# A change to a kernel

A Trainium2 kernel in Tile. Each change is traced through the code before it is run; then its result is given, and at the end why.

## The inputs

From the reference program:

~~~python
D_MODEL = 1024
BATCH = 1
SEQ = 1024
DEPTH = 1
DEC_BATCH = 1
DEC_SEQ = 64
PAST_LEN = 512
CHUNK = 64
Q_BLOCK = 128
D_MIX = D_MODEL
D_ATTN = D_MIX // 2
D_SSM = D_MIX - D_ATTN
N_HEADS = 8
QK_NOPE = 64
QK_ROPE = 32
V_DIM = D_ATTN // N_HEADS
KV_LORA = 256
Q_LORA = 768
ROPE_THETA = 10000.0
SSM_GROUP = 16
N_SSM_GROUPS = D_SSM // SSM_GROUP
SSM_STATE = 64
D_FF = 4 * D_MODEL
D_IN = Q_LORA + KV_LORA + QK_ROPE + D_SSM
SPLITS = (Q_LORA, Q_LORA + KV_LORA, Q_LORA + KV_LORA + QK_ROPE)
SOFTMAX_SCALE = (QK_NOPE + QK_ROPE) ** -0.5
EPS = 1e-6
NEG_INF = -1e30
kernel_name = "hybrid_mla_s5_streaming_step"
_first_inputs = setup_inputs
_narrow_inputs = setup_inputs
~~~

The reference program's inputs, by name, type and shape:

~~~text
x_prompt: float32 [1, 1024, 1024]
x_sample: float32 [1, 64, 1024]
cache_kv_latent: float32 [1, 1, 512, 256]
cache_k_rope: float32 [1, 1, 512, 32]
state_ssm_re: float32 [1, 1, 32, 64]
state_ssm_im: float32 [1, 1, 32, 64]
g_mix: float32 [1, 1024]
w_in: float32 [1, 1024, 1568]
g_q_a: float32 [1, 768]
w_q_up: float32 [1, 768, 768]
g_kv_a: float32 [1, 256]
w_kv_up: float32 [1, 256, 1024]
a_re: float32 [1, 32, 64]
a_im: float32 [1, 32, 64]
log_step: float32 [1, 32]
b_re: float32 [1, 32, 64, 16]
b_im: float32 [1, 32, 64, 16]
c_re: float32 [1, 32, 16, 64]
c_im: float32 [1, 32, 16, 64]
d_skip: float32 [1, 512]
w_glu: float32 [1, 512, 512]
g_attn_out: float32 [1, 512]
g_ssm_out: float32 [1, 512]
w_out: float32 [1, 1024, 1024]
g_mlp: float32 [1, 1024]
w_up: float32 [1, 1024, 4096]
w_down: float32 [1, 4096, 1024]
g_final: float32 [1024]
~~~

## The kernel

This version passes the check below. Parts that the changes do not touch are left out, as marked.

~~~python
import math
from contextlib import ExitStack
import numpy as np
import concourse.bass as bass
import concourse.tile as tile
from concourse import mybir
from concourse._compat import with_exitstack
F32 = mybir.dt.float32
F32R = mybir.dt.float32r
I32 = mybir.dt.int32
AF = mybir.ActivationFunctionType
ALU = mybir.AluOpType
PSUM = bass.MemoryType.PSUM
NT = 1088
NP = 1024
# ... lines 16 to 18 left out
EPS = 1e-6
# ... lines 20 to 23 left out
def tile_hybrid_step(ctx: ExitStack, tc: tile.TileContext, I: dict, O: dict):
    nc = tc.nc
    act, dve, pool, pe = nc.scalar, nc.vector, nc.gpsimd, nc.tensor
    const = ctx.enter_context(tc.tile_pool(name="const", bufs=1))
# ... lines 28 to 30 left out
    def pg(shape, name, dt=F32):
        return pages.tile(shape, dt, tag="pg", name=name)
    ps1 = psum
    def psb(name):
        return ps1.tile([128, 512], F32, tag="b", name=name)
    def psa(name):
        return ps1.tile([128, 2, 512], F32, tag="a", name=name, bufs=2)
    def lo_sub(eng, out, src, hi):
        eng.tensor_tensor(out, src, hi, op=ALU.subtract)
    def f(ap):
        return ap.bitcast(F32)
    ident = const.tile([128, 128], F32, name="ident")
# ... lines 43 to 45 left out
    g_at, g_ss, g_ml, g_fi = gains[:, 16:20], gains[:, 20:24], gains[:, 24:32], gains[:, 32:40]
    ones = const.tile([128, 1], F32, name="ones")
    pool.memset(ones, 1.0)
    hpi = const.tile([128, 1], F32, name="hpi")
    act.activation(hpi, ones, AF.Copy, scale=math.pi / 2)
# ... lines 51 to 57 left out
    def col_sums(ps, sq, c0, n, base=0):
        for i, m in tok_tiles(c0, n):
            pe.matmul(ps[:m, i:i + 1], lhsT=sq[:, 128 * i - base:128 * i - base + m], rhs=ones, start=True, stop=True)
    def rsqrt_col(out, ps, dim, tmp, pre=None, eps=EPS):
        v, t = tmp
        if pre is None:
            dve.tensor_scalar(v, ps, 1.0 / dim, eps, op0=ALU.mult, op1=ALU.add)
        else:
            dve.scalar_tensor_tensor(v, ps, 1.0 / dim, pre, op0=ALU.mult, op1=ALU.mult)
            dve.tensor_scalar(v, v, EPS, None, op0=ALU.add)
        act.activation(out, v, AF.Sqrt)
        dve.reciprocal(out, out)
        dve.tensor_tensor(t, out, out, op=ALU.mult)
        dve.scalar_tensor_tensor(t, t, -0.5, v, op0=ALU.mult, op1=ALU.mult)
        dve.scalar_tensor_tensor(out, t, 1.5, out, op0=ALU.add, op1=ALU.mult)
    def rows_from(dst, col, c0, n, name):
        ps = psb(name)
# ... lines 75 to 88 left out
    ph1t = pt_.enter_context(tc.tile_pool(name="ph1t", bufs=1))
    ps_ = ExitStack()
    phs = ps_.enter_context(tc.tile_pool(name="phs", bufs=1, side="right"))
    def st(shape, name, dt=F32):
        return ph1.tile(shape, dt, tag="st", name=name, bufs=4)
    def raw1(shape, name):
        return ph1.tile(shape, F32, tag="raw", name=name, bufs=2)
    def load_split(src, ncol, name, he="a", le="d"):
# ... lines 97 to 116 left out
    def wu_load(half, k):
        wr = st([128, 4, 272], f"wur{half}{k}")
# ... lines 119 to 128 left out
        c0 = 16 * half
# ... lines 130 to 151 left out
    def cq_evac(mt, ci, ps):
        c0, n = CH[ci]
# ... lines 154 to 156 left out
        else:
            s_ = ph1t.tile([128, 384], F32, name=f"sqq{mt}_{ci}", tag="sqt", bufs=2)
# ... lines 159 to 169 left out
    NF = 4
    first = [a1[:, 0], a1[:, 1]] + [psb(f"pu{i}") for i in range(2, NF)]
# ... lines 172 to 174 left out
    def square(kt):
# ... lines 176 to 178 left out
        else:
            sq = st([128, NT], f"sq{kt}")
# ... lines 181 to 183 left out
    for kt in range(8):
# ... lines 185 to 192 left out
        if kt == 0:
            w = ph1.tile([128, 2, 1024], F32R, tag="w", name="wa0", bufs=NW)
            wr = raw1([128, 1024], "wa0r")
# ... lines 196 to 204 left out
        act.activation(xhk, xr, AF.Copy, scale=g_mix[:, kt:kt + 1])
# ... lines 206 to 210 left out
        for ci, (c0, n) in enumerate(CH):
# ... lines 212 to 233 left out
        rsqrt_col(rcol[q, c], psx[q, c], 1024, [t[q, c] for t in ctmp])
# ... lines 235 to 252 left out
        ps = psb(f"pu{i}")
        for kt in range(8):
# ... lines 255 to 277 left out
        dve.tensor_scalar(out, a, s1, s2, op0=o1, op1=o2)
    def stt(out, a, s, b, o1, o2):
        dve.scalar_tensor_tensor(out, a, s, b, op0=o1, op1=o2)
# ... lines 281 to 296 left out
    def round_(out, a, scale=None):
# ... lines 298 to 306 left out
    ang, kk, rr = small(), small(), small()
# ... lines 308 to 316 left out
    sn, ab, cs = small(), small(), small()
    act.activation(sn, rr, AF.Sin)
    act.activation(ab, rr, AF.Abs)
    act.activation(cs, ab, AF.Sin, bias=hpi, scale=-1.0)
# ... lines 321 to 384 left out
    def ssm_pair(p):
# ... lines 386 to 388 left out
        for table, n, (xr_, xi_), raw, ra, rb in (
                (pwr, 4, (Bb[:, 0, p], Bb[:, 1, p]), Wr, slice(0, 2), slice(1, 3)),
                (pw, 5, (c_re[:, p], c_im[:, p]), Hr, slice(0, 3, 2), slice(1, 4, 2))):
# ... lines 392 to 428 left out
        act.activation(tA, iot, AF.Copy, scale=fhp)
        act.activation(tB, iot, AF.Copy, scale=fhp, bias=MAGIC)
        stt(tA, tB, MAGIC, tA, ALU.subtract, ALU.subtract)
        stt(tA, iot, nfl[:, p:p + 1], tA, ALU.mult, ALU.add)
        act.activation(tB, tA, AF.Copy, bias=MAGIC)
# ... lines 434 to 439 left out
        for r in range(2):
            o = V[:, r, 0:272]
            wh, wl = Wh[:, 128 * r:128 * r + 128], Wl[:, 128 * r:128 * r + 128]
# ... lines 443 to 484 left out
        for _ in range(n):
# ... lines 486 to 507 left out
        for out, s_ in ((qsc, SCALE), (qsn, -SCALE)):
# ... lines 509 to 515 left out
        ps = psb(f"pv{i}")
        for kt in range(8):
# ... lines 518 to 523 left out
    def split_cq(kt):
# ... lines 525 to 527 left out
        src = cq[kt // 2][:, kt % 2]
        act.copy(cqh[kt // 2][:, kt % 2], src)
        lo_sub(pool if str(kt) in '5' else dve, cql[kt // 2][:, kt % 2], src, f(cqh[kt // 2][:, kt % 2]))
# ... lines 531 to 564 left out
    for kt in range(6):
# ... lines 566 to 573 left out
    def stats_kv():
        pskv = psb("pskv")
        for ci, (c0, n) in enumerate(CH):
            s2 = ph1t.tile([128, 384], F32, name=f"s2{ci}", tag="sqt", bufs=2)
# ... lines 578 to 586 left out
        c0, n = CH[ci]
# ... lines 588 to 633 left out
    for mt in range(6):
# ... lines 635 to 651 left out
        if mt == 4:
            rt = pg([128, 2, NT], "rot")
            rot = [rt[:, 0], rt[:, 1]]
        for ci, (c0, n) in enumerate(CH):
# ... lines 656 to 669 left out
        for c0, n in CH[::-1]:
# ... lines 671 to 687 left out
    def rotated_sample(ta):
        ps = psb("pqr1")
        for j in range(2):
            pe.transpose(ps[:64, 128 * j:128 * j + 128], ta[:, j], ident)
        X = raw1([64, 256], "qrx")
# ... lines 693 to 696 left out
        ps = psb("pqr2")
# ... lines 698 to 716 left out
    def w_kv(kt, mt):
        col = 256 * mt + 128 * kt
# ... lines 719 to 726 left out
        ps = psb(f"pkc{mt}")
        for kt in range(2):
# ... lines 729 to 738 left out
    l4i = pw[:, 1, :, 4][:, :, None].to_broadcast([128, 16, 2])
# ... lines 740 to 743 left out
    pool.tensor_tensor(ft[:, 0], ft[:, 0], ft[:, 1], op=ALU.subtract)
# ... lines 745 to 747 left out
    nc.sync.dma_start(O["fin"], fo)
    ps_.close()
    pq_ = ExitStack()
    phq = pq_.enter_context(tc.tile_pool(name="phq", bufs=1, side="right"))
# ... lines 752 to 755 left out
    nc.sync.dma_start(mraw, I["mrow"])
    act.copy(mrow, mraw)
    def rope_keys():
        for z in (kT_h, kT_l):
            pool.memset(f(z[0:32, 1]), 0.0)
        for g in range(2):
            pkr = psb(f"pkr{g}")
            for i in range(4):
                pe.transpose(pkr[:32, 128 * i:128 * i + 128], kr[:, 4 * g + i], ident)
            yield
            for r0, b in ((64, 0), (32, 1)):
                o = slice(512 * g, 512 * g + 512)
                act.copy(kT_h[r0:r0 + 32, b, o], pkr[:32])
                lo_sub(dve, kT_l[r0:r0 + 32, b, o], pkr[:32], f(kT_h[r0:r0 + 32, b, o]))
            yield
    kp, vp = [None, None], [None, None]
    def keys(mt, ci):
        c0, n = CH[ci]
        ps = psb(f"pk_{mt}_{c0}")
        for kt in range(2):
# ... lines 776 to 778 left out
        if n > m:
            act.copy(kn[0][:, mt], ps[:, m:n])
            lo_sub(dve, kn[1][:, mt], ps[:, m:n], f(kn[0][:, mt]))
    def values_new(i):
        ps = psb(f"pv{i}")
        m = 64 if i == 8 else 128
        for kt in range(2):
            c = slice(128 * i, 128 * i + m)
# ... lines 787 to 792 left out
    def split_v(v, ps):
        z = ps.rearrange("p (k c) -> p k c", k=4)
        act.copy(v[:, :, 0], z)
        lo_sub(dve, v[:, :, 1], z, f(v[:, :, 0]))
# ... lines 797 to 799 left out
    qsd = const.tile([128, 2, 4, 128], F32R, name="qsd", tag="sqc")
# ... lines 801 to 812 left out
    aS = const.tile([128, 4, 64], F32, name="aS")
    def head_rows(h):
        if h % 2 == 0:
            return slice(0, 64), 64, slice(0, 96)
        return slice(64, 128), 32, slice(0, 128)
    def load_v(src, nj, name, h, rows=128, dst=None, j0=0):
        if VHP and rows == 128 and nj == 8:
            (pool if VHP == 1 else dve).tensor_copy(dst[:rows, j0:j0 + nj, 0:64], src)
        else:
            act.copy(dst[:rows, j0:j0 + nj, 0:64], src)
        lo_sub(pool, dst[:rows, j0:j0 + nj, 64:128], src, f(dst[:rows, j0:j0 + nj, 0:64]))
    staged = {}
    NMP = 0; STP = 1; VHP = 2
    def stage(mt):
        out = []
        for src, x in ((qn, "q"), (kp, "k")):
            t = pg([128, 2, NT], f"st{x}{mt}", F32R)
            z = src[mt // 2][:, mt % 2, 0:NP]
# ... lines 831 to 834 left out
            lo_sub(dve if STP == 3 and mt > 0 else pool, t[:, 1, 0:NP], z, f(t[:, 0, 0:NP]))
            out.append(t)
        staged[mt] = out
    for j in range(2):
        for b in range(2):
            rn, c = slice(64 * b, 64 * b + 64), slice(64 * b, 64 * b + 64)
            src, o = qn[j][rn, :, NP:NT], slice(2 * j, 2 * j + 2)
            act.copy(qs[0][rn, o, c], src)
            lo_sub(pool, qs[1][rn, o, c], src, f(qs[0][rn, o, c]))
# ... lines 844 to 846 left out
    for r0 in (0, 32):
        for a in range(2):
            nc.sync.dma_start(ckr[r0:r0 + 32, a, 32 * a:32 * a + 256], I["ckr"][:, 256 * a:256 * a + 256])
    pkr = psb("pkrs")
    pe.transpose(pkr[:32, 0:128], kr[:, 8], ident)
# ... lines 852 to 858 left out
    lo_sub(dve, KR[64:96], ckr[0:32], f(KR[0:32]))
    def sample_pair(mt):
        S = psa(f"Ss{mt}")
# ... lines 862 to 871 left out
        dve.tensor_reduce(nm, Sf, axis=mybir.AxisListType.XY, op=ALU.max)
# ... lines 873 to 875 left out
        act.activation(Pt.rearrange("p (a c) -> p a c", a=2), Sf, AF.Exp, bias=nm, scale=qsc[:, 8:9],
# ... lines 877 to 881 left out
        tr = psb(f"trs{mt}")
        tn = psb(f"trn{mt}")
        for j in range(4):
            c0 = 320 * (j // 2) + 128 * (j % 2)
            pe.transpose(tr[:, 128 * j:128 * j + 128], Pt[:, c0:c0 + 128], ident)
        pe.transpose(tn[:64, 0:128], Pt[:, 256:320], ident)
        for q, j, src in ((slice(0, 128), slice(0, 4), tr.rearrange("p (j q) -> p j q", j=4)),
                          (slice(0, 64), slice(4, 5), tn[:64, None, 0:128])):
            act.copy(PT[0][q, j], src)
            lo_sub(dve, PT[1][q, j], src, f(PT[0][q, j]))
        yield
        po = psb(f"pos{mt}")
# ... lines 894 to 900 left out
        o = ph1.tile([128, 128], F32, name=f"os{mt}", tag="os", bufs=2)
        for b in range(2):
            rn = slice(64 * b, 64 * b + 64)
            act.activation(o[rn, 0:64], po[rn, 64 * b:64 * b + 64], AF.Copy, scale=rv[rn])
            stt(o[0:64, 64 * b:64 * b + 64], po[rn, 128 + 64 * b:192 + 64 * b], rv[rn], o[rn, 0:64], ALU.mult, ALU.add)
        yield
        pt = psb(f"pot{mt}")
        pe.transpose(pt[:, 0:64], o[0:64], ident[:64, :64])
# ... lines 909 to 912 left out
    def hpump():
        nonlocal h, wait
        if h < 4 and len(heads) < HN and wait <= 0:
            heads.append([sample_pair(h), 0])
            h, wait = h + 1, HW
        wait -= 1
        for g in list(heads):
# ... lines 920 to 922 left out
            try:
                next(g[0])
# ... lines 925 to 929 left out
    def direct(h):
        rn = head_rows(h)[0]
        for z, (hi, lo) in ((qn[0], (qT_h[h], qT_l[h])), (kp[0], (kT_h[:, h], kT_l[:, h]))):
            act.copy(hi[rn], z[rn, 0, 0:NP])
            lo_sub(dve if h == 0 else pool, lo[rn], z[rn, 0, 0:NP], f(hi[rn]))
    def rope_queries(h):
        _, r0, _ = head_rows(h)
# ... lines 937 to 940 left out
    def early_queries():
        pt_.close()
        phr = pr_.enter_context(tc.tile_pool(name="phr", bufs=1, side="right"))
        qT_h[0] = phr.tile([128, NP], F32R, name="qT_h0")
        qT_l[0] = phr.tile([128, NP], F32R, name="qT_l0")
        early_q.append(1)
        rope_queries(0)
        direct(0)
    pr_ = ExitStack()
    if RK == 0:
        others.append((0, rope_keys()))
# ... lines 952 to 957 left out
    vc = [pg([128, 2, 4, 2, 128], "vc0", F32R), ph1.tile([128, 2, 4, 2, 128], F32R, name="vc1", tag="w", bufs=NW)]
    if RK == 1:
        others.append((0, rope_keys()))
    for i in range(4):
        ps = psb(f"pvc{i}")
        c = slice(128 * i, 128 * i + 128)
        for kt in range(2):
# ... lines 965 to 971 left out
    if RK == 2:
        others.append((0, rope_keys()))
    nv = new_values()
    if NV == 0:
        others.append((0, nv))
    while h < 4 or heads:
# ... lines 978 to 982 left out
        elif len(heads) == 0 or NV == 1:
            next(nv, None)
# ... lines 985 to 987 left out
    while others:
        tick()
    for _ in nv:
        pass
# ... lines 992 to 994 left out
    ph2 = pb.enter_context(tc.tile_pool(name="ph2", bufs=1))
    aT = [pg([128, 2, NT], "aT0"), None]
# ... lines 997 to 1001 left out
    def p2(shape, dt, name, tag, bufs):
        if tag in early:
            return early.pop(tag)
        return ph2.tile(shape, dt, name=name, tag=tag, bufs=bufs)
# ... lines 1006 to 1011 left out
    def head_load(h):
# ... lines 1013 to 1018 left out
        for x, (hi, lo) in enumerate(((qT_h[b], qT_l[b]), (kT_h[:, b], kT_l[:, b]))):
            for j, dst in enumerate((hi, lo)):
# ... lines 1021 to 1025 left out
    def scores(h, i):
        _, _, rk = head_rows(h)
        b = h % 2
        W = 128 * (i + 1)
        S = psb(f"S{h}_{i}")[:, None, :] if i in SB else psa(f"S{h}_{i}")
        q = slice(128 * i, 128 * i + 128)
        for bank in range((W + 511) // 512):
# ... lines 1033 to 1035 left out
            last = c0 + n == W
            pe.matmul(o, lhsT=qT_h[b][rk, q], rhs=kT_h[rk, b, c0:c0 + n], start=True, stop=False)
            pe.matmul(o, lhsT=qT_h[b][rk, q], rhs=kT_l[rk, b, c0:c0 + n], start=False, stop=False)
            pe.matmul(o, lhsT=qT_l[b][rk, q], rhs=kT_h[rk, b, c0:c0 + n], start=False, stop=not last)
            if last:
# ... lines 1041 to 1043 left out
        dve.tensor_reduce(nm, Sf, axis=mybir.AxisListType.X, op=ALU.max)
        (pool if NMP and i < NMP else dve).tensor_scalar(nm, nm, qsn[:, i:i + 1], None, op0=ALU.mult)
        Pt = p2([128, NP], F32, f"P{h}_{i}", "P", 3)
        return Pt, lambda: act.activation(Pt[:, 0:W], Sf, AF.Exp, bias=nm, scale=qsc[:, i:i + 1], accum_out=rs[:, i, h:h + 1])
    def transposes(h, i, Pt, PTh, PTl):
        c = slice(128 * (i % 2), 128 * (i % 2) + 128)
        for j0 in range(0, i + 1, 4):
            nj = min(4, i + 1 - j0)
            tr = psb(f"tr{h}_{i}_{j0}")
            for j in range(nj):
                pe.transpose(tr[:, 128 * j:128 * j + 128], Pt[:, 128 * (j0 + j):128 * (j0 + j) + 128], ident)
            src = tr[:, 0:128 * nj].rearrange("p (j q) -> p j q", q=128)
            act.copy(PTh[:, j0:j0 + nj, c], src)
            lo_sub(dve, PTl[:, j0:j0 + nj, c], src, f(PTh[:, j0:j0 + nj, c]))
    def values(h, g, PTh, PTl, vh):
        po = psb(f"po{h}_{g}")
        nj = 2 * g + 2
        c = slice(0, 256)
# ... lines 1062 to 1066 left out
        kt = h // 2
        r = slice(64 * (h % 2), 64 * (h % 2) + 64)
        o = aT[kt // 2][r, kt % 2, 256 * g:256 * g + 256]
        act.copy(o, po[64:128, 0:256])
        dve.tensor_tensor(o, po[0:64, 0:256], o, op=ALU.add)
    rinv = const.tile([128, 8, 8], F32, name="rinv")
    sq_a = const.tile([128, NT], F32, name="sq_a", tag="sqc")
    def squares(kt, c0, n):
        a = aT[kt // 2][:, kt % 2, c0:c0 + n]
        if kt == 0:
            act.activation(sq_a[:, c0:c0 + n], a, AF.Square)
        else:
            t = p2([128, 512], F32, f"sa{kt}_{c0}", "ri", 2)
            act.activation(t[:, :n], a, AF.Square)
            pool.tensor_tensor(sq_a[:, c0:c0 + n], sq_a[:, c0:c0 + n], t[:, :n], op=ALU.add)
    def norm_pair(kt):
        dve.reciprocal(rinv[:, :, 2 * kt:2 * kt + 2], rs[:, 0:8, 2 * kt:2 * kt + 2])
        ri = []
        for g in range(2):
            ri.append(p2([128, 512], F32, f"ri{kt}_{g}", "ri", 2).rearrange("p (i h c) -> p i h c", i=4, h=2))
            pool.tensor_copy(ri[g], rinv[:, 4 * g:4 * g + 4, 2 * kt:2 * kt + 2][:, :, :, None].to_broadcast([128, 4, 2, 64]))
        yield
        for g in range(2):
            ps = psb(f"pri{kt}_{g}")
            for i in range(4):
                pe.transpose(ps[:, 128 * i:128 * i + 128], ri[g][:, i].rearrange("p h c -> p (h c)"), ident)
            a = aT[kt // 2][:, kt % 2, 512 * g:512 * g + 512]
# ... lines 1094 to 1096 left out
    def sample_out(j):
        act.copy(aT[j][:, :, 1024:1088], aS[:, 2 * j:2 * j + 2])
# ... lines 1099 to 1106 left out
    def glu_load():
        for j in range(2):
            h_, l_ = pg([128, 2, NT], f"yh{j}", F32R), pg([128, 2, NT], f"yl{j}", F32R)
            for k in range(2):
                act.copy(h_[:, k], yT[j][:, k])
                lo_sub(pool, l_[:, k], yT[j][:, k], f(h_[:, k]))
                yield
            w = pg([128, 2, 1024], f"wg{j}", F32R)
            split_w(p2([128, NP], F32, f"wgr{j}", "P", 3), w, I["w_glu"][j], "a", "p")
            glu_in.append((h_, l_, w))
            yield
    def back(n):
        h, i, Pt = pend.pop(0)
        if i % 2 == 0:
            k = ORD.index(i) // 2 % 2
            PTs[h, i // 2] = [pg([128, 8, 256], f"PT{x}{h}_{i}", F32R) if k else
                              p2([128, NBS[0], 256], F32R, f"PT{x}{h}_{i}", f"PT{x}", 1) for x in "hl"]
# ... lines 1124 to 1126 left out
        ready.append((h, i))
    def flush():
        for g in list(later):
            try:
                next(g)
            except StopIteration:
                later.remove(g)
        while ready:
            h, i = ready.pop(0)
            if i % 2 == 1:
                values(h, i // 2, *PTs.pop((h, i // 2)), vhs[h])
            if h % 2 == 1 and i == ORD[7]:
                later.append(norm_pair(h // 2))
    ready, later = [], []
    GS, GM = 48, 1
    for n, (h, i) in enumerate(items):
# ... lines 1143 to 1147 left out
        if (h, ip) == (4, 0):
            aT[1] = pg([128, 2, NT], "aT1")
# ... lines 1150 to 1152 left out
        if n > GS and n % GM == 0:
            next(gl, None)
        Pt, ex = scores(h, i)
        pend.append((h, i, Pt))
# ... lines 1157 to 1160 left out
    while pend:
        flush()
        back(0)
    while ready or later:
        flush()
    pb.close()
    pr_.close()
    pq_.close()
    pc = ExitStack()
    ph3 = pc.enter_context(tc.tile_pool(name="ph3", bufs=1))
    def rq(shape, name, dt=F32):
        return ph3.tile(shape, dt, name=name, tag="rq", bufs=6)
    def t384(name):
        return rq([128, 512], name)
    def wr8(shape, name, dt=F32):
        return ph3.tile(shape, dt, name=name, tag="wr", bufs=2)
    def wo4(shape, name, dt=F32):
        return ph3.tile(shape, dt, name=name, tag="wo", bufs=6)
    def load3(src, name, kind, he="a", le="p"):
        w = pg([128, 2, 1024], name, F32R) if kind == "p" else wr8([128, 2, 1024], name, F32R)
        split_w(wo4([128, 1024], name + "r"), w, src, he, le)
        return w
    cth = [ph3.tile([128, 9], F32, name=f"cth{j}") for j in range(3)]
    sq_s = rq([128, NT], "sq_s")
    def col_rsqrt(ps, dim, eps=EPS):
        for m, c in ((128, slice(0, 8)), (64, slice(8, 9))):
            rsqrt_col(cth[0][:m, c], ps[:m, c], dim, [t[:m, c] for t in cth[1:]], eps=eps)
    def glu(mt):
        w = glu_in[mt // 2][2]
        for ci, (c0, n) in enumerate(CH):
            ps = psb(f"pg{mt}_{ci}")
            for kt in range(4):
                col = 512 * (mt % 2) + 128 * kt
                lh, ll = w[:, 0, col:col + 128], w[:, 1, col:col + 128]
# ... lines 1195 to 1198 left out
            sg = t384(f"sg{mt}_{ci}")
            act.activation(sg[:, :n], ps[:, :n], AF.Tanh, scale=0.5)
            y_ = yT[mt // 2][:, mt % 2, c0:c0 + n]
            stt(y_, sg[:, :n], 1.0, y_, ALU.add, ALU.mult)
            if mt == 0:
                act.activation(sq_s[:, c0:c0 + n], y_, AF.Square)
            else:
                s_ = t384(f"ss{mt}_{ci}")
                act.activation(s_[:, :n], y_, AF.Square)
                pool.tensor_tensor(sq_s[:, c0:c0 + n], sq_s[:, c0:c0 + n], s_[:, :n], op=ALU.add)
    NHE = dict(pra='2', prs='x')
    NLE = dict(pra='012', prs='13')
    def normed(src, gain, rows, hi, lo, name):
        for ci, (c0, n) in enumerate(CH):
            rows_from(rows[:, c0:c0 + n], cth[0], c0, n, f"{name}{ci}")
            yield
        for ci, (c0, n) in enumerate(CH):
            for kt in range(4):
                z = src[kt // 2][:, kt % 2, c0:c0 + n]
                stt(z, z, gain[:, kt:kt + 1], rows[:, c0:c0 + n], ALU.mult, ALU.mult)
                hh_ = hi[kt // 2][:, kt % 2, c0:c0 + n]
                if str(kt) in NHE[name]:
                    dve.tensor_copy(hh_, z)
                else:
                    act.copy(hh_, z)
                lo_sub(pool if str(kt) in NLE[name] else dve, lo[kt // 2][:, kt % 2, c0:c0 + n], z, f(hh_))
            yield
    WHE, WLE = '02', '2357'
    def wo_load(kt):
        w = load3(I["w_out"][kt], f"wo{kt}", "ppwwpppp"[kt], "d" if str(kt) in WHE else "a", "p" if str(kt) in WLE else "d")
        return w[:, 0], w[:, 1]
    wo = [wo_load(kt) for kt in range(4)]
    glu(0)
    psn = psb("psn_a")
    col_sums(psn, sq_a, 0, NT)
    col_rsqrt(psn, 512)
# ... lines 1235 to 1242 stand in the diff
        for t in range(2):
# ... lines 1244 to 1250 stand in the diff
    psum = ctx.enter_context(tc.tile_pool(name="psum2", bufs=4, space=PSUM))
    dram = ctx.enter_context(tc.tile_pool(name="spill", bufs=1, space=bass.MemoryType.DRAM))
    def psa(name):
        return psum.tile([128, 2, 512], F32, tag="a", name=name)
    def psb(name):
        return psa(name)[:, 0]
    def rows_from(dst, col, c0, n, name):
        ps = psb(name)
        for i, m in tok_tiles(c0, n):
            pe.transpose(ps[:, 128 * i - c0:128 * i - c0 + m], col[:m, i:i + 1].to_broadcast([m, 128]), ident[:m, :m])
        act.copy(dst, ps[:, :n])
    live = []
    def pump(n=1):
        for _ in range(n):
            for g in list(live):
                try:
                    next(g)
                except StopIteration:
                    live.remove(g)
    def wo_part(w, zh, zl_, c, t, mp):
        c0 = NH * t + NC * c
        ps = psa(f"pw{c}{t}_{mp}")
        for k in range(2):
            m_ = slice(128 * (2 * mp + k), 128 * (2 * mp + k) + 128)
            o = ps[:, k, :NC]
            for kt in range(4):
                rh, rl = zh[kt // 2][:, kt % 2, c0:c0 + NC], zl_[kt // 2][:, kt % 2, c0:c0 + NC]
                pe.matmul(o, lhsT=w[kt][0][:, m_], rhs=rh, start=(kt == 0), stop=False)
                pe.matmul(o, lhsT=w[kt][0][:, m_], rhs=rl, start=False, stop=False)
                pe.matmul(o, lhsT=w[kt][1][:, m_], rhs=rh, start=False, stop=(kt == 3))
        o = hp[c][t][:, 2 * mp:2 * mp + 2]
        dve.tensor_tensor(o, ps[:, :, :NC], o, op=ALU.add)
        pump()
    def ssm_norm():
        psn = psb("psn_s")
        col_sums(psn, sq_s, 0, NT)
        col_rsqrt(psn, 512, 4 * EPS)
        yield
        yield
        yield from normed(yT, g_ss, sq_s, sh, sl, "prs")
        wo2.extend(wo_load(4 + kt) for kt in range(4))
    wo2 = []
    parts = [(c, t) for c in range(2) for t in range(2)]
    order = [(c, t, mp) for mp in range(4) for c, t in parts]
    for c, t, mp in order[:2]:
        wo_part(wo, ah, al, c, t, mp)
    live.append(ssm_norm())
    for c, t, mp in order[2:]:
        wo_part(wo, ah, al, c, t, mp)
# ... lines 1300 to 1334 stand in the diff
        w = ahead.pop(0)
        ahead.extend([x for x in [next(wst, None)] if x is not None])
        return w
    hs = dram.tile([128, 8, NT], F32, name="hs")
    rd = [dram.tile([2, 128, 7, NH], F32, name=f"rd{g}") for g in range(8)]
    TT = 68
    col = [ph3.tile([128, 8], F32, name=f"col{j}") for j in range(3)]
    Hop = [[], []]
    def sums(sq, name):
        ps = psb(name + "s")
        for t in range(2):
            for j in range(4):
                pe.matmul(ps[:TT, 4 * t + j:4 * t + j + 1], lhsT=sq[:, t, TT * j:TT * j + TT], rhs=ones,
                          start=True, stop=True)
        return ps
    def inv_rows(ps, name):
        rsqrt_col(col[0][:TT], ps[:TT, 0:8], 1024, [t[:TT] for t in col[1:]])
        yield
        pr_ = psa(name + "r")
        for t in range(2):
            for j in range(4):
                pe.transpose(pr_[:, t, TT * j:TT * j + TT], col[0][:TT, 4 * t + j:4 * t + j + 1].to_broadcast([TT, 128]),
                             ident[:TT, :TT])
# ... lines 1358 to 1376 stand in the diff
            for kt in range(4 * k, 4 * k + 4):
                z = hp[c][t][:, kt]
                stt(z, z, g_ml[:, kt:kt + 1], rows[:, t], ALU.mult, ALU.mult)
            return hp[c][t][:, 4 * k:4 * k + 4]
        def operand(src, le):
            h = pg([128, 2, 4, NC], f"ho{c}_{len(Hop[c])}", F32R)
            act.copy(h[:, 0], src)
            lo_sub(le, h[:, 1], src, f(h[:, 0]))
            Hop[c].append(h)
        b11 = quarter(0, 0)
        operand(b11, dve)
        yield
        b12 = quarter(0, 1)
        t1 = rq([128, 4, NC], f"nt1{c}")
        dve.tensor_tensor(t1, b12, b11, op=ALU.subtract)
        operand(t1, dve)
        yield
        b22 = quarter(1, 1)
        t2 = rq([128, 4, NC], f"nt2{c}")
        dve.tensor_tensor(t2, b22, t1, op=ALU.subtract)
        operand(t2, dve)
        yield
        t3 = rq([128, 4, NC], f"nt3{c}")
        dve.tensor_tensor(t3, b22, b12, op=ALU.subtract)
        operand(b22, dve)
        yield
        operand(t3, dve)
        yield
        b21 = quarter(1, 0)
        operand(b21, dve)
        yield
        dve.tensor_tensor(t2, b21, t2, op=ALU.subtract)
        operand(t2, dve)
    def three(o, l, r, first, last):
        (lh, ll), (rh, rl) = l, r
        pe.matmul(o, lhsT=lh, rhs=rh, start=first, stop=False, skip_group_check=True)
        pe.matmul(o, lhsT=lh, rhs=rl, start=False, stop=False, skip_group_check=True)
        pe.matmul(o, lhsT=ll, rhs=rh, start=False, stop=last, skip_group_check=True)
    def up_product(w, o, i, c, first):
# ... lines 1416 to 1502 stand in the diff
        z = rq([128, 2, NH], f"rs{k}{t}{h}")
        j = 4 * k + 2 * h
        nc.sync.dma_start(z, hs[:, j:j + 2, NH * t:NH * t + NH])
        o = q4[k][t][:, 2 * h:2 * h + 2]
        dve.tensor_tensor(o, o, z, op=ALU.add)
    def dn_product(w, o, g, i, jl, c, first):
        for k in range(2):
            l = [w[:, x, 256 * k + 128 * jl:256 * k + 128 * jl + 128] for x in range(2)]
            r = [Top[g][i][:, x, k, NC * c:NC * c + NC] for x in range(2)]
            three(o[:, c, :NC], l, r, first and k == 0, k == 1)
    TAKE = [[(0, 0)], [(1, 1)], [(0, 1)], [(0, 1)], [(1, 1)], [(0, 0)], [(1, 0)]]
    def dn_evac(i, o, m, cs):
        for k, t in TAKE[i]:
            z = q4[k][t][:, m].rearrange("p (c n) -> p c n", c=2)[:, cs[0]:cs[-1] + 1]
            if (k, t, m) in begun:
                dve.tensor_tensor(z, o[:, cs[0]:cs[-1] + 1, :NC], z, op=ALU.add)
            else:
                begun.add((k, t, m))
                act.copy(z, o[:, :, :NC])
    sqp = []
    def final_first():
        for c in range(2):
            cc = slice(NC * c, NC * c + NC)
            sqp.append(rq([128, 2, NC], f"fsq{c}"))
            for t in range(2):
                s_ = rq([128, 2, 2, NC], f"fp{c}{t}")
                for k in range(2):
                    act.activation(s_[:, k], q4[k][t][:, 0:2, cc], AF.Square)
                pool.tensor_tensor(s_[:, 0], s_[:, 0], s_[:, 1], op=ALU.add)
                pool.tensor_tensor(sqp[c][:, t], s_[:, 0, 0], s_[:, 0, 1], op=ALU.add)
                yield
        for k in range(2):
            for j in range(2):
                for t in range(2):
# ... lines 1537 to 1572 stand in the diff
            made = {}
            for cs in ([[0], [1]] if last else [[0, 1]]):
                if last and cs == [0]:
                    live.append(final_first())
# ... lines 1577 to 1582 stand in the diff
                        o = made[x, jl]
                        for c in cs:
                            first = (x, jl, c) not in made
                            made[x, jl, c] = 1
                            dn_product(w, o, g, i, jl, c, first)
                        dn_evac(i, o, 2 * jp + jl, cs)
                    if (jp == 0 and i >= 3) or (jp == 1 and i < 3):
                        next(tst, None)
# ... lines 1591 to 1601 stand in the diff
def _perm():
    cols = []
    for i in range(8):
        for t in range(4):
            cols += [128 * i + 4 * c + t for c in range(32)]
    for t in range(4):
        cols += [1024 + 4 * c + t for c in range(16)]
    return np.array(cols)
def _constants(perm):
    f4 = np.float32
    pos = np.where(np.arange(NT) < NP, np.arange(NT), np.arange(NT) - NP + 512).astype(f4)
    inv = (f4(10000.0) ** (-(np.arange(16, dtype=f4) * f4(2.0)) / f4(32.0))).astype(f4)
    ang = (pos[:, None] * inv[None, :]).astype(f4)
    cos, sin = np.cos(ang).astype(f4)[perm], np.sin(ang).astype(f4)[perm]
    kcs = np.zeros((128, 9, 2, 16), f4)
    for k, t in enumerate((cos, sin)):
        kcs[:, :8, k] = t[:NP].reshape(8, 128, 16).transpose(1, 0, 2)
        kcs[:, 8, k].reshape(4, 32, 16)[:, :16] = t[NP:].reshape(4, 16, 16)
    qcs = np.stack([np.tile(cos.T, (8, 1)), np.tile(sin.T, (8, 1))], 1)
    low = (np.arange(128) % 32 < 16).astype(f4)
    mrow = np.concatenate([low, (1 - low) * f4(-1e30)])[None]
    iot = np.concatenate([np.arange(256), np.arange(16)]).astype(f4)
    return {"ident": np.eye(128, dtype=f4), "kcs": kcs, "qcs": qcs, "mrow": mrow,
            "iot": np.broadcast_to(iot, (128, 272))}
def _layout(i):
    perm = _perm()
    d = _constants(perm)
    a = {k: np.asarray(v) for k, v in i.items()}
    x = np.concatenate([a["x_prompt"][0], a["x_sample"][0]], 0)[perm]
# ... lines 1631 to 1635 left out
    col = lambda v: v.reshape(-1, 128).T
    d["gains"] = np.concatenate([col(a[k].reshape(-1)) for k in
# ... lines 1638 to 1651 left out
    d["w_up"] = tiles(a["w_up"][0], 8).reshape(16, 2, 128, 2, 512).transpose(0, 2, 1, 3, 4).reshape(16, 128, 4, 512)
    wd = a["w_down"][0].reshape(8, 2, 2, 128, 2, 2, 256)
    d["w_dn"] = wd.transpose(0, 5, 3, 4, 2, 1, 6).reshape(16, 128, 4, 512)
    d["cl"] = a["cache_kv_latent"][0, 0].T.reshape(2, 128, 512).transpose(1, 0, 2)
    d["ckr"] = a["cache_k_rope"][0, 0].T
    s_ = lambda v: v.reshape(16, 2, 64).transpose(1, 2, 0).reshape(128, 16)
    rep = lambda v: s_(np.repeat(v.reshape(32, 1), 64, 1))
    b_ = lambda v: v.reshape(16, 2, 64, 16).transpose(1, 2, 0, 3).reshape(128, 256)
    dsk = np.tile(a["d_skip"][0].reshape(16, 32).T, (4, 1))
    d["ssm"] = np.concatenate([
        s_(a["a_re"][0]), s_(a["a_im"][0]), rep(a["log_step"][0]), dsk,
        s_(a["state_ssm_re"][0, 0]), s_(a["state_ssm_im"][0, 0]),
# ... lines 1664 to 1666 left out
_OUTS = {"y": (128, 8, NT), "lat": (128, 2, NT), "kr": (128, 9, 32), "fin": (128, 2, 16, 2)}
def _build(nc, shapes):
    I = {k: nc.dram_tensor(f"in_{k}_dram", s, F32, kind="ExternalInput").ap() for k, s in shapes.items()}
    O = {k: nc.dram_tensor(f"out_{k}_dram", s, F32, kind="ExternalOutput").ap() for k, s in _OUTS.items()}
    with tile.TileContext(nc, schedule_with_timeline_sim=True) as tc:
        tile_hybrid_step(tc, I, O)
# ... lines 1673 to 1683 left out
def kernel(**inputs):
    import concourse.bacc as _bacc
    from concourse.bass_utils import run_bass_kernel_spmd as _run
    arrays = _layout(inputs)
    nc = _bacc.Bacc("TRN2", target_bir_lowering=False, num_devices=1)
    _build(nc, {k: v.shape for k, v in arrays.items()})
    r = _run(nc, [{f"in_{k}_dram": v for k, v in arrays.items()}], core_ids=[0])
    return _results({k: r.results[0][f"out_{k}_dram"] for k in _OUTS})
~~~

## The check

Each version is built for the chip and then run in the instruction-level simulator with its race detector on. The run must end, and the outputs must be finite and agree with the reference within bounds. A version can fail by a data race, a semaphore race, a deadlock, NaN or inf, wrong values, a read of memory that it has not written, or a refusal by the build. The simulator fills memory that was never written with NaN and refuses most reads of bytes that still belong to an earlier tile. Tile gives a tile its slot at its first write; tiles of one tag take their slots in the order in which the code first writes them, while other ready work may be reordered; a deadlock over slots is found when the kernel is built. The race detector takes semaphore waits and drains, with what follows from them, as order. Queue order serves between TensorE's matmuls and transposes, except in the row-tile case below; on another engine it does not order a compute instruction's write after an earlier compute instruction's read, whatever the distance. It also counts as data races, when nothing orders them, two engines on one PSUM bank and 32-partition quadrant, reads included; two matmuls from different row tiles of one tiling mode into one bank and quadrant; and two Pool instructions in which different Q7 cores both read or both write the same 16 partitions, the cores being counted from each operand's start partition. A wait on an engine's compute instruction covers its earlier compute instructions. Most reads of SBUF or PSUM bytes last written under another tensor's name are refused, padding included.

## Change 1, to the kernel above

~~~diff
--- before.py
+++ after.py
@@ -1235,8 +1235,9 @@
     glu(1)
     ah = [pg([128, 2, NT], f"ah{j}", F32R) for j in range(2)]
     al = [pg([128, 2, NT], f"al{j}", F32R) for j in range(2)]
-    for _ in normed(aT, g_at, sq_a, ah, al, "pra"):
-        pass
+    na = normed(aT, g_at, sq_a, ah, al, "pra")
+    for _ in range(3):
+        next(na)
     NH, NC = NT // 2, NT // 4
     hp = [[pg([128, 8, NC], f"hp{c}{t}") for t in range(2)] for c in range(2)]
     for c in range(2):
@@ -1244,7 +1245,10 @@
             c0 = NH * t + NC * c
             nc.sync.dma_start(hp[c][t], I["x"][:, :, c0:c0 + NC].rearrange("k p c -> p k c"))
     glu(2)
+    next(na)
     glu(3)
+    for _ in na:
+        pass
     sh = [pg([128, 2, NT], f"sh{j}", F32R) for j in range(2)]
     sl = [pg([128, 2, NT], f"sl{j}", F32R) for j in range(2)]
     pp_.close()
@@ -1300,35 +1304,45 @@
     while live:
         pump()
     SEQ = "XYXYXZX"
-    SETS = [0, 1, 0, 1, *range(2, 32)]
+    SETS = [(0, 1), *((n,) for n in range(2, 16)), (0, 1), *((n,) for n in range(16, 32))]
     def w_stream():
-        for j, n in enumerate(SETS):
-            raw = wr8([128, 4, 512], f"wr{j}")
-            nc.sync.dma_start(raw, I["w_up"][n] if n < 16 else I["w_dn"][n - 16])
-            a11, a12, a21, a22 = (raw[:, q] for q in range(4))
-            s_ = ph3.tile([128, 512], F32, name=f"ws{j}", tag="ws", bufs=2)
+        raws = {}
+        def load(j):
+            if j < len(SETS) and j not in raws:
+                raws[j] = [wr8([128, 4, 512], f"wr{j}_{n}") for n in SETS[j]]
+                for n, raw in zip(SETS[j], raws[j]):
+                    nc.sync.dma_start(raw, I["w_up"][n] if n < 16 else I["w_dn"][n - 16])
+        for j, ns in enumerate(SETS):
+            load(j)
+            ss = [ph3.tile([128, 512], F32, name=f"ws{j}_{n}", tag="ws", bufs=2) for n in ns]
             for i in range(7):
-                src = s_
-                if i == 0:
-                    src = a11
-                elif i == 1:
-                    dve.tensor_tensor(s_, a21, a22, op=ALU.add)
-                elif i == 2:
-                    dve.tensor_tensor(s_, s_, a11, op=ALU.subtract)
-                elif i == 3:
-                    dve.tensor_tensor(s_, a12, s_, op=ALU.subtract)
-                elif i == 4:
-                    dve.tensor_tensor(a21, a11, a21, op=ALU.subtract)
-                    src = a21
-                else:
-                    src = (a12, a22)[i - 5]
-                if i == 6 and n == 31:
-                    w = const.tile([128, 2, 512], F32R, name=f"wl{j}_{i}", tag="sqc")
-                else:
-                    w = wo4([128, 2, 512], f"wl{j}_{i}", F32R)
-                act.copy(w[:, 0], src)
-                lo_sub(pool, w[:, 1], src, f(w[:, 0]))
-                yield w
+                for n, raw, s_ in zip(ns, raws[j], ss):
+                    a11, a12, a21, a22 = (raw[:, q] for q in range(4))
+                    src = s_
+                    if i == 0:
+                        src = a11
+                    elif i == 1:
+                        dve.tensor_tensor(s_, a21, a22, op=ALU.add)
+                    elif i == 2:
+                        dve.tensor_tensor(s_, s_, a11, op=ALU.subtract)
+                    elif i == 3:
+                        dve.tensor_tensor(s_, a12, s_, op=ALU.subtract)
+                    elif i == 4:
+                        dve.tensor_tensor(a21, a11, a21, op=ALU.subtract)
+                        src = a21
+                    else:
+                        src = (a12, a22)[i - 5]
+                    if i == 6 and n == 31:
+                        w = const.tile([128, 2, 512], F32R, name=f"wl{j}_{i}", tag="sqc")
+                    else:
+                        w = wo4([128, 2, 512], f"wl{j}_{n}_{i}", F32R)
+                    act.copy(w[:, 0], src)
+                    late = j > 0 and len(ns) > 1 and i in (2, 4) and n == 0
+                    lo_sub(dve if late else pool, w[:, 1], src, f(w[:, 0]))
+                    if i == 2 and len(ns) == 1 and j + 1 < len(SETS) and len(SETS[j + 1]) == 1:
+                        load(j + 1)
+                    yield w
+            del raws[j]
     wst = w_stream()
     ahead = []
     def w_next():
@@ -1358,19 +1372,22 @@
         rows = rq([128, 2, NC], name + "rows")
         act.copy(rows, pr_[:, :, :NC])
         return rows
-    def mlp_norm(c):
-        sq = rq([128, 2, NC], f"nsq{c}")
-        for t in range(2):
-            s1, s2 = rq([128, 4, NC], f"ns{c}{t}a"), rq([128, 4, NC], f"ns{c}{t}b")
-            act.activation(s1, hp[c][t][:, 0:4], AF.Square)
+    nsq = []
+    def norm_sq(c, t, mp, part):
+        if mp == 1:
+            part[c, t] = rq([128, 4, NC], f"ns{c}{t}a")
+            act.activation(part[c, t], hp[c][t][:, 0:4], AF.Square)
+        elif mp == 3:
+            s1, s2 = part[c, t], rq([128, 4, NC], f"ns{c}{t}b")
             act.activation(s2, hp[c][t][:, 4:8], AF.Square)
             e = dve if t else pool
             e.tensor_tensor(s1, s1, s2, op=ALU.add)
             e.tensor_tensor(s1[:, 0:2], s1[:, 0:2], s1[:, 2:4], op=ALU.add)
-            e.tensor_tensor(sq[:, t], s1[:, 0], s1[:, 1], op=ALU.add)
+            e.tensor_tensor(nsq[c][:, t], s1[:, 0], s1[:, 1], op=ALU.add)
             c0 = NH * t + NC * c
             nc.sync.dma_start(hs[:, :, c0:c0 + NC], hp[c][t])
-            yield
+    def mlp_norm(c):
+        sq = nsq[c]
         rows = yield from inv_rows(sums(sq, f"n{c}"), f"n{c}")
         yield
         def quarter(k, t):
@@ -1416,87 +1433,105 @@
         for kt in range(4):
             l = [w[:, x, 128 * kt:128 * kt + 128] for x in range(2)]
             r = [Hop[c][i][:, x, kt] for x in range(2)]
-            three(o[:, c, :NC], l, r, first and kt == 0, kt == 3)
+            three(o, l, r, first and kt == 0, kt == 3)
     def relu2(z):
         stt(z, z, 0.0, z, ALU.max, ALU.mult)
-    def up_evac(i, b, o, rt, cs):
-        c = slice(cs[0], cs[-1] + 1)
-        z = lambda k, q: rt[k][:, q].rearrange("p (c n) -> p c n", c=2)[:, c]
-        o = o[:, c, :NC]
-        if i == 0:
-            act.copy(z(0, 0), o)
-        elif i == 1:
-            act.copy(z(1, 1), o)
-        elif i == 2:
-            act.copy(z(1, 0), o)
+    def up_evac(i, o, z):
+        if i in (0, 1, 2):
+            act.copy(z(*((0, 0), (1, 1), (1, 0))[i]), o)
         elif i in (3, 4, 5):
-            k, q = ((1, 0), (1, 1), (0, 0))[i - 3]
-            dve.tensor_tensor(z(k, q), o, z(k, q), op=ALU.add)
-            relu2(z(k, q))
+            z = z(*((1, 0), (1, 1), (0, 0))[i - 3])
+            dve.tensor_tensor(z, o, z, op=ALU.add)
+            relu2(z)
         else:
-            act.activation(z(0, 1), o, AF.Relu)
-            stt(z(0, 1), o, 0.0, z(0, 1), ALU.max, ALU.mult)
-    def up_sums(b, rt):
-        (b11, b21), (b12, b22) = ([t[:, q] for q in range(2)] for t in rt)
+            z = z(0, 1)
+            act.activation(z, o, AF.Relu)
+            stt(z, o, 0.0, z, ALU.max, ALU.mult)
+    def up_sums(b, parts):
         g, k = b // 2, b % 2
-        out = lambda s0, z: nc.sync.dma_start(rd[g][k][:, s0:s0 + z.shape[1]], z)
         rc, re = rq([128, 2, NH], f"rc{b}"), rq([128, 2, NH], f"re{b}")
-        dve.tensor_tensor(rc[:, 0], b12, b11, op=ALU.subtract)
-        dve.tensor_tensor(rc[:, 1], b22, rc[:, 0], op=ALU.subtract)
-        out(1, rc)
-        dve.tensor_tensor(re[:, 0], b22, b12, op=ALU.subtract)
-        dve.tensor_tensor(re[:, 1], b21, rc[:, 1], op=ALU.subtract)
-        nc.sync.dma_start(rd[g][k][:, 4:7:2], re)
-        nc.sync.dma_start(rd[g][k][:, 0:6:5], rt[0])
-        out(3, rt[1][:, 1:2])
+        out = rd[g][k]
+        for cs, rt in parts:
+            (b11, b21), (b12, b22) = ([t[:, q] for q in range(2)] for t in rt)
+            c_, e_ = rc[:, :, cs], re[:, :, cs]
+            dve.tensor_tensor(c_[:, 0], b12, b11, op=ALU.subtract)
+            dve.tensor_tensor(c_[:, 1], b22, c_[:, 0], op=ALU.subtract)
+            dve.tensor_tensor(e_[:, 0], b22, b12, op=ALU.subtract)
+            dve.tensor_tensor(e_[:, 1], b21, c_[:, 1], op=ALU.subtract)
+            nc.sync.dma_start(out[:, 0:6:5, cs], rt[0])
+            nc.sync.dma_start(out[:, 3:4, cs], rt[1][:, 1:2])
+        nc.sync.dma_start(out[:, 1:3], rc)
+        nc.sync.dma_start(out[:, 4:7:2], re)
     for _ in range(4):
         ahead.append(next(wst))
+    part = {}
     for c in range(2):
+        nsq.append(rq([128, 2, NC], f"nsq{c}"))
         for t in range(2):
             for mp in range(4):
                 wo_part(wo2, sh, sl, c, t, mp)
+                norm_sq(c, t, mp, part)
         live.append(mlp_norm(c))
-    def up_set(b, cs, rt):
-        made = {}
-        for i, x in enumerate(SEQ):
-            w = w_next()
-            first = x not in made
-            if first:
-                made[x] = psa(f"{x}{b}_{cs[0]}")
-            for c in cs:
-                while len(Hop[c]) <= i:
-                    pump()
-                up_product(w, made[x], i, c, first)
-            up_evac(i, b, made[x], rt, cs)
-            pump()
-            if b == 15 and i >= 1:
-                next(tst)
-    def r_tiles(b):
-        return [rq([128, 2, NH], f"r{x}{b}") for x in "ab"]
-    Top = {}
+    Top, rrs = {}, {}
+    def rr_load(n):
+        for m in range(rr_n[0], min(n + 1, 56)):
+            g, i = divmod(m, 7)
+            rrs[m] = rq([128, 2, NH], f"rr{g}_{i}")
+            nc.sync.dma_start(rrs[m], rd[g][:, :, i].rearrange("k p c -> p k c"))
+            rr_n[0] = m + 1
+    rr_n = [0]
     def t_stream():
         for g in range(8):
             Top[g] = []
             for i in range(7):
-                z = rq([128, 2, NH], f"rr{g}_{i}")
-                nc.sync.dma_start(z, rd[g][:, :, i].rearrange("k p c -> p k c"))
+                rr_load(7 * g + i + 1)
+                z = rrs.pop(7 * g + i)
                 h = pg([128, 2, 2, NH], f"to{g}_{i}", F32R)
                 act.copy(h[:, 0], z)
                 lo_sub(dve, h[:, 1], z, f(h[:, 0]))
                 Top[g].append(h)
                 yield
     tst = t_stream()
-    rts = [r_tiles(b) for b in range(2)]
-    for c in range(2):
-        for b in range(2):
-            up_set(b, [c], rts[b])
-            if c == 1:
-                up_sums(b, rts[b])
+    hold = pg([128, 2, 2, 2, NC], "hold")
+    def up_pair(c):
+        rt = [[hold[:, s_, k] if c == 0 else rq([128, 2, NC], f"rb{s_}{k}") for k in range(2)] for s_ in range(2)]
+        made = {}
+        for i, x in enumerate(SEQ):
+            first = x not in made
+            if first:
+                made[x] = psa(f"{x}p{c}")
+            for s_ in range(2):
+                w = w_next()
+                while len(Hop[c]) <= i:
+                    pump()
+                o = made[x][:, s_, :NC]
+                up_product(w, o, i, c, first)
+                up_evac(i, o, lambda k, q: rt[s_][k][:, q])
+            pump()
+            if c == 1 and 1 <= i < 5:
+                next(tst)
+        return rt
+    def up_set(b):
+        rt = [rq([128, 2, NH], f"r{x}{b}") for x in "ab"]
+        made = {}
+        for i, x in enumerate(SEQ):
+            w = w_next()
+            first = x not in made
+            if first:
+                made[x] = psa(f"{x}{b}")
+            for c in range(2):
+                while len(Hop[c]) <= i:
+                    pump()
+                up_product(w, made[x][:, c, :NC], i, c, first)
+            up_evac(i, made[x][:, :, :NC], lambda k, q: rt[k][:, q].rearrange("p (c n) -> p c n", c=2))
+            pump()
+        up_sums(b, [(slice(0, NH), rt)])
+    up_pair(0)
     for b in range(2, 16):
-        rt = r_tiles(b)
-        up_set(b, [0, 1], rt)
-        up_sums(b, rt)
-    next(tst)
+        up_set(b)
+    rt = up_pair(1)
+    for s_ in range(2):
+        up_sums(s_, [(slice(0, NC), [hold[:, s_, k] for k in range(2)]), (slice(NC, NH), rt[s_])])
     q4 = [[pg([128, 4, NH], f"q{k}{t}") for t in range(2)] for k in range(2)]
     begun = set()
     def residual(k, t, h):
@@ -1537,36 +1572,48 @@
                     z = q4[k][t][:, j]
                     act.activation(z, z, AF.Copy, scale=g_fi[:, 4 * k + j:4 * k + j + 1])
                 yield
-    def final_norm(c):
+    def final_half(c, t):
         cc = slice(NC * c, NC * c + NC)
-        ps = psb(f"f{c}s")
-        for t in (1, 0):
-            s_ = rq([128, 2, 2, NC], f"fs{c}{t}")
-            for k in range(2):
-                act.activation(s_[:, k], q4[k][t][:, 2:4, cc], AF.Square)
-            dve.tensor_tensor(s_[:, 0], s_[:, 0], s_[:, 1], op=ALU.add)
-            parts = [sqp[c][:, t], s_[:, 0, 0], s_[:, 0, 1]]
-            if c == 0:
-                dve.tensor_tensor(s_[:, 0, 0], s_[:, 0, 0], s_[:, 0, 1], op=ALU.add)
-                dve.tensor_tensor(s_[:, 0, 0], s_[:, 0, 0], parts[0], op=ALU.add)
-                parts = parts[1:2]
+        end = c == 1 and t == 0
+        ps = psb(f"f{c}{t}s")
+        sq = rq([128, 2, 2, NC], f"fs{c}{t}")
+        ks = (0, 1)
+        def col_sum(z, n):
             for j in range(4):
-                for n, z in enumerate(parts):
-                    pe.matmul(ps[:TT, 4 * t + j:4 * t + j + 1], lhsT=z[:, TT * j:TT * j + TT], rhs=ones,
-                              start=(n == 0), stop=(n == len(parts) - 1))
-            for k in range(2):
-                for j in range(2, 4):
-                    z = q4[k][t][:, j, cc]
-                    act.activation(z, z, AF.Copy, scale=g_fi[:, 4 * k + j:4 * k + j + 1])
+                pe.matmul(ps[:TT, j:j + 1], lhsT=z[:, TT * j:TT * j + TT], rhs=ones, start=(n == 0), stop=(n == 4),
+                          skip_group_check=True)
+        def gain(k, j):
+            z = q4[k][t][:, j, cc]
+            act.activation(z, z, AF.Copy, scale=g_fi[:, 4 * k + j:4 * k + j + 1])
+        for j in range(4):
+            for n, z in enumerate([sqp[c][:, t]]):
+                pe.matmul(ps[:TT, j:j + 1], lhsT=z[:, TT * j:TT * j + TT], rhs=ones, start=True, stop=False,
+                          skip_group_check=True)
+        for k in ks:
+            for j in range(2):
+                act.activation(sq[:, k, j], q4[k][t][:, 2 + j, cc], AF.Square)
+            if not (end and k == 1):
+                for j in range(2):
+                    gain(k, 2 + j)
+            for j in range(2):
+                col_sum(sq[:, k, j], 3 + k if j else 2)
             yield
-        rows = yield from inv_rows(ps, f"f{c}")
-        for t in range(2):
-            for k in range(2):
-                z = q4[k][t][:, :, cc]
-                dve.tensor_tensor(z, z, rows[:, t][:, None, :].to_broadcast([128, 4, NC]), op=ALU.mult)
-                c0 = NH * t + NC * c
-                nc.sync.dma_start(O["y"][:, 4 * k:4 * k + 4, c0:c0 + NC], z)
-                yield
+        cl_ = [x[:TT, 4 * t:4 * t + 4] for x in col]
+        rsqrt_col(cl_[0], ps[:TT, 0:4], 1024, cl_[1:])
+        pr_ = psb(f"f{c}{t}r")
+        for j in range(4):
+            pe.transpose(pr_[:, TT * j:TT * j + TT], cl_[0][:, j:j + 1].to_broadcast([TT, 128]), ident[:TT, :TT])
+        c0 = NH * t + NC * c
+        for k in range(2):
+            for h in range(2):
+                z = q4[k][t][:, 2 * h:2 * h + 2, cc]
+                if end and k == 1 and h == 1:
+                    for j in range(2):
+                        stt(z[:, j], z[:, j], g_fi[:, 6 + j:7 + j], pr_[:, :NC], ALU.mult, ALU.mult)
+                else:
+                    dve.tensor_tensor(z, z, pr_[:, None, :NC].to_broadcast([128, 2, NC]), op=ALU.mult)
+                (nc.scalar if end and h else nc.sync).dma_start(O["y"][:, 4 * k + 2 * h:4 * k + 2 * h + 2, c0:c0 + NC], z)
+            yield
     for g in range(8):
         for jp in range(2):
             last = g == 7 and jp == 1
@@ -1577,6 +1624,8 @@
                     ws = [w_next() for _ in range(7)]
                 for i, x in enumerate(SEQ):
                     w = ws[i] if last else w_next()
+                    while g == 0 and jp == 0 and len(Top[0]) < min(7, i + 2):
+                        next(tst)
                     for jl in range(2):
                         if (x, jl) not in made:
                             made[x, jl] = psa(f"d{x}{g}{jp}{jl}")
@@ -1591,11 +1640,16 @@
                     if 2 <= g < 6 and i == 3:
                         residual((g - 2) // 2, (g - 2) % 2, jp)
                     pump()
-                if last:
-                    if cs == [0]:
-                        while live:
-                            pump()
-                    live.append(final_norm(cs[0]))
+                    if last and cs == [1] and i == 4:
+                        live.append(final_half(1, 1))
+                    elif last and cs == [1] and i == 5:
+                        live.append(final_half(1, 0))
+                        pump()
+                if last and cs == [0]:
+                    while live:
+                        pump()
+                    live.append(final_half(0, 1))
+                    live.append(final_half(0, 0))
     while live:
         pump()
     pc.close()
~~~

### Trace

1. Hunks in order.
- 1235/1244: `normed` for "pra" is split. There are three `next(na)` before the `hp` DMAs, one between `glu(2)` and `glu(3)`, and the rest after. Touches tag "pg" (`hp`, `ah`, `al`).
- 1300: `SETS` becomes tuples, with (0, 1) first and again after 2..15. `w_stream` interleaves two raws. Tags "wr" (2), "ws" (2), "wo" (6).
- 1358: the squares move out of `mlp_norm` into `norm_sq`. Tag "rq" (6), `nsq`, DRAM `hs`.
- 1416: `up_product` takes its `o` ready sliced; `up_evac`, `up_sums` and `up_set` are reshaped; new `rr_load`, `up_pair`; new page `hold`. DRAM `rd`, PSUM "a".
- 1537: `final_norm(c)` becomes `final_half(c, t)`.
- 1577/1591: a `while` feeds `Top[0]`; the final halves are queued at new points.

2. Split of `normed`. The `sqt` tiles of width 384 hold a whole chunk, so `CH` has three entries. Three `next` calls then run the three `rows_from` yields, and the fourth does chunk 0. Could the pages lock? `hp` is now first written before `ah`/`al`. At the fourth `next`, the live pages include `aT` 2, `yh`/`yl` 4, `wg1`, two "p" weights and `hp` 4, that is 13, and `ah`/`al` want four more. If they wait, `glu(3)` frees `yh`, `yl` and `wg1`. `glu(3)` takes only PSUM and "rq" tiles and reads nothing of `ah`, so the wait has a way out.

3. `w_stream`, first trips. j=0 loads `wr0_0` and `wr0_1` into the two "wr" slots; their former holders, the "w" kinds of `wo`, are last read in `order[2:]`, already emitted. Tiles come out as (i=0,n=0),(0,1),(1,0), and so on. `up_pair` takes them as i outer, `s_` inner, which matches. `s_` is written at i=1, used at 2 and 3, and `a21` is replaced at i=4 after its last use in i=1. Middle trip j=1 (n=2): at i=2 `load(2)` needs the slot of set 0, which is finished. j=14 (n=15): the next set is a pair, so nothing is prefetched; j=15 loads two at its start. `ahead` of 4 plus the popped one plus none pending fits "wo" 6.

4. "rq" in `norm_sq`. mp=1 covers kt 0..3 after `wo_part` mp 0 and 1; mp=3 covers 4..7. With `mlp_norm(0)` pumped during c=1, the write order is rows, `ns10a`, t1, `ns10b`, `nsq1`, t2, t3, `ns11a`, `ns11b`. The most live together is 6 or fewer, because t1 has gone before t3 and the rows go at `quarter(1, 0)`.

5. `up_pair` in PSUM. `made[x][:, s_, :NC]` is 272 fp32 = 1088 bytes in bank `s_` of a two-bank tile. `first` is computed before the `s_` loop, so each bank gets its own start; a clear of bits covers only its own bank. The evacuation slices `rt[s_][k][:, q]` are [128, 272] on both sides. Index table in `up_evac`: (0,0),(1,1),(1,0), then (1,0),(1,1),(0,0), then (0,1), as before.

6. `hold` is 8·272·4 = 8704 bytes, one page of [128, 2, NT]. From b=2 on, 14 `Hop` pages plus `hold` are live, 15 in all. The page count stands in the left-out lines, so this is undecided and carries no finding.

7. Who writes `rd[0]` before its first read? The reader is `rr_load`: `nc.sync.dma_start(rrs[m], rd[g][:, :, i].rearrange(...))` with `g, i = divmod(m, 7)`. The driver is `t_stream`, starting at g=0, which calls `rr_load(7 * g + i + 1)`. The writer is `up_sums(b, parts)` with `g, k = b // 2, b % 2`, so `rd[0]` is written only by b=0 and b=1.

8. The order by hand. `up_pair(0)` fills `hold` and calls no `up_sums`. `up_set(2)` to `up_set(15)` write `rd[1]` to `rd[7]`. Then `rt = up_pair(1)` runs, holding `if c == 1 and 1 <= i < 5: next(tst)`. At i=1 the first `next(tst)` runs `rr_load(1)`, with m=0 and m=1: it reads `rd[0][:, :, 0]` and `rd[0][:, :, 1]`. At i=2, 3, 4 it reads columns 2, 3, 4. Only after `up_pair(1)` returns does `for s_ in range(2): up_sums(s_, ...)` make the first writes of `rd[0]`.

9. Could the dependency tracking still put the write first? The accesses are recorded in code order, so the five loads come before the writes; the later `out` DMAs are at most held behind the loads. In the version before, `up_sums(0)` and `up_sums(1)` ran before the b=15 calls of `next(tst)`, so `rd[0]` was full. Here `sets` 0 and 1 finish last, yet `t_stream` still starts at g=0. `Top[0][0..3]` are then split from bytes nobody wrote, and `rrs[4]` too. The `while g == 0 ... next(tst)` only adds the later operands; it reloads nothing.

10. The "rq" count there. Four `rb`, plus `rr0_4` waiting, plus `rc0` make 6, and `re0` needs a seventh. `rr0_4` is released by `act.copy(h[:, 0], z)`, which waits for no later "rq" tile, so this can go on if it is drawn forward. It is no certain lock.

11. `final_half`. `ps` starts with `sqp` (n=0 start) and ends at n=4 in column j. Another column's start clears the bits of the whole bank and quadrants. Are partial sums lost? All four starts come first, each clearing the earlier bits, so column 0's later matmul without `start` finds its bit clear and overwrites the `sqp` share. Per the Trainium skill's PSUM page, a second `first_mm` in one bank and quadrant makes the earlier group's next matmul overwrite. Columns 0..2 lose the `sqp` part; column 3 keeps it. The old code ran each j's group to the end before the next start. This is a second, independent fault giving wrong values, but it is met much later.

12. Weighing. The load of `rd[0]` before any write is certain on every schedule and comes before the down projection. The PSUM loss in `final_half` would come only at the end. The forecast is a read of never-written memory.

Verdict before the run: it reads memory that it has not written, or goes out of bounds (chance of passing: 3 in 100).

### Result

The version produced NaN or inf.

~~~text
NonfiniteError: rd0_7010 has 139264 nan elements, 100%
~~~

## Trying a fix

Steps 7 to 9 found it: the 139264 NaN elements are 2·128·544, one whole column of `rd[0]`, loaded by `rr_load` before `up_sums(0)` and `up_sums(1)`. The four `next(tst)` calls belong behind those. Step 11's split sums are mended too, by closing each column's group.

~~~diff
--- before.py
+++ after.py
@@ -1509,6 +1509,4 @@
                 up_evac(i, o, lambda k, q: rt[s_][k][:, q])
             pump()
-            if c == 1 and 1 <= i < 5:
-                next(tst)
         return rt
     def up_set(b):
@@ -1533,4 +1531,6 @@
     for s_ in range(2):
         up_sums(s_, [(slice(0, NC), [hold[:, s_, k] for k in range(2)]), (slice(NC, NH), rt[s_])])
+    for _ in range(4):
+        next(tst)
     q4 = [[pg([128, 4, NH], f"q{k}{t}") for t in range(2)] for k in range(2)]
     begun = set()
@@ -1579,15 +1579,7 @@
         sq = rq([128, 2, 2, NC], f"fs{c}{t}")
         ks = (0, 1)
-        def col_sum(z, n):
-            for j in range(4):
-                pe.matmul(ps[:TT, j:j + 1], lhsT=z[:, TT * j:TT * j + TT], rhs=ones, start=(n == 0), stop=(n == 4),
-                          skip_group_check=True)
         def gain(k, j):
             z = q4[k][t][:, j, cc]
             act.activation(z, z, AF.Copy, scale=g_fi[:, 4 * k + j:4 * k + j + 1])
-        for j in range(4):
-            for n, z in enumerate([sqp[c][:, t]]):
-                pe.matmul(ps[:TT, j:j + 1], lhsT=z[:, TT * j:TT * j + TT], rhs=ones, start=True, stop=False,
-                          skip_group_check=True)
         for k in ks:
             for j in range(2):
@@ -1596,7 +1588,10 @@
                 for j in range(2):
                     gain(k, 2 + j)
-            for j in range(2):
-                col_sum(sq[:, k, j], 3 + k if j else 2)
             yield
+        zs = [sqp[c][:, t], *(sq[:, k, j] for k in ks for j in range(2))]
+        for j in range(4):
+            for n, z in enumerate(zs):
+                pe.matmul(ps[:TT, j:j + 1], lhsT=z[:, TT * j:TT * j + TT], rhs=ones, start=(n == 0), stop=(n == 4),
+                          skip_group_check=True)
         cl_ = [x[:TT, 4 * t:4 * t + 4] for x in col]
         rsqrt_col(cl_[0], ps[:TT, 0:4], 1024, cl_[1:])
~~~

All four early loads now follow both writers of `rd[0]`, and `Top[0]` exists before the `while` reads it; from i=3 of the first down pass its count is unchanged. Each column of `ps` ends before the next start. The "rq" tail holds two `sqp` and four `fs` tiles, exactly six. A remaining risk is a slot lock or another hidden fault in the left-out lines. Chance of passing: 82 in 100.

The patched version passed the check.

The pass confirms that the loads of `rd[0]` behind `up_sums` cure the fault; the patched version was not run on a chip. "All four early loads" is wrong: four `next(tst)` calls load five columns. Their overlap with `up_pair(1)` is given up, as is the early issue of the `sqp` matmuls; `start=(j == 0)` on those would keep it by the skill's rule, but no run tried that. The count of six for the "rq" tail leaves out the four `fp` tiles, and its six tiles are not all live together in code order: the matmuls that last read the `fs` tiles of c = 0 come before the first writes of those of c = 1. No run tested the sums hunk alone.

## Why change 1 failed

The deciding rule is the check's: memory that was never written holds NaN. Dependency tracking follows code order, so loads recorded first can only hold back the later writes; they cannot wait for them. In the kernel before the change, `up_sums` for b = 0 and 1 ran before the b = 15 `next(tst)` calls.

The fault is real on a chip too: its DRAM would supply leftover bytes for these operands, giving wrong outputs.

The trace in hindsight. The cause was foreseen: steps 7 and 8 decided it. The result came as a nonfinite value, where the forecast named a read of unwritten memory; it is the same event.

Step 10 names too little for the release of `rr0_4`: `lo_sub(dve, h[:, 1], z, f(h[:, 0]))` reads it as well, so its slot is free only after both; that too waits for no later "rq" tile. The patched version loads `rr0_4` only after the `up_sums` calls in code order, so that count no longer arises there. Step 2's three chunks and step 6's page count rest on left-out lines; the patched version keeps the split of `normed` and `hold`, and its pass shows that neither leads to a refusal or a lock in that version; it does not show the two counts themselves.

Step 11's second fault was not reached by a run of the failing version. By the skill's PSUM rule it is real: columns 0 to 2 lose the `sqp` share. The patched version does not have it, since each column's five matmuls end before the next column's `start`. Its pass does not show what the old order would have given.

To carry over. When a change moves the writer or the reader of a buffer, run the reader by hand from its first trip and confirm that the bytes it reads are written earlier in code order.
